# A change to a kernel

A Trainium2 kernel in raw Bass. Each change is traced through the code before it is run; then its result is given, and at the end why.

## The inputs

From the reference program:

~~~python
D_MODEL = 1024
BATCH = 1
SEQ = 512
DEPTH = 2
CHUNK = 64
N_MIXERS = 2
N_A = (DEPTH + 1) // 2
N_B = DEPTH // 2
D_RNN = D_MODEL
RG_BLOCKS = 4
RG_BW = D_RNN // RG_BLOCKS
CONV_W = 4
RG_C = 8.0
SB_HEADS = 16
SB_HEAD_DIM = D_MODEL // SB_HEADS
Q_BLOCK = 128
D_FF = int(math.ceil(8 * D_MODEL / 3 / 256) * 256)
RMS_EPS = 1e-6
GRID_W = 64
HEAD_DIM = 64
BLOCK = 128
A_HEADS = 8
A_KV = 2
B_HEADS = 8
B_KV = 2
WINDOW = 128
C_HEADS = 16
NA_ROWS = 8
NA_COLS = 16
MEM_LEN = 256
M_HEADS = 4
M_HEAD_DIM = 128
MEM_W = M_HEADS * M_HEAD_DIM
REL_BUCKETS = 32
REL_MAX_DIST = 128
ROPE_THETA = 10000.0
EPS = 1e-6
MIX_EVEN = A_HEADS * HEAD_DIM + B_HEADS * HEAD_DIM + MEM_W
MIX_ODD = C_HEADS * HEAD_DIM + MEM_W
SPLIT_EVEN = [A_HEADS * HEAD_DIM, A_KV * HEAD_DIM, A_KV * HEAD_DIM,
              B_HEADS * HEAD_DIM, B_KV * HEAD_DIM, B_KV * HEAD_DIM,
              MEM_W, MIX_EVEN]
IN_EVEN = sum(SPLIT_EVEN)
IN_ODD = sum(SPLIT_ODD)
N_EVEN = (DEPTH + 1) // 2
def setup_inputs(seed=0):
    out = dict(first_inputs(seed))
    for name, value in second_inputs(seed + 1).items():
        if name != "x":
            out[name + "_2"] = value
    return out
def setup_inputs(seed=0):
    import zlib
    import numpy as np
    out = dict(_drawn_inputs(seed))
    spreads = {}
    factors = {'norm_mix_g': 3.058,
     'norm_ffn_g': 2.798,
     'a_b_r': 8.0,
     'a_b_i': 8.0,
     'final_g': 2.829,
     'norm_gain_2': 5.211,
     'mem_norm_gain_2': 8.0,
     'q_norm_a_2': 8.0,
     'k_norm_a_2': 8.0,
     'sink_b_2': 8.0,
     'rel_bias_2': 3.503}
    for name, (base, spread) in spreads.items():
        noise = np.random.default_rng([zlib.crc32(name.encode()), seed]).standard_normal(out[name].shape)
        drawn = base * np.exp(spread * noise) if base else spread * noise
        out[name] = __import__('jax').numpy.asarray(drawn.astype(out[name].dtype))
    for name, factor in factors.items():
        out[name] = (out[name] * factor).astype(out[name].dtype)
    return out
~~~

## The kernel

This version passes the check below. Parts that the changes do not touch are left out, as marked.

~~~python
import math
from contextlib import ExitStack
import numpy as np
import concourse.bass as bass
from concourse import mybir
ACT = mybir.ActivationFunctionType
ALU = mybir.AluOpType
AX = mybir.AxisListType
F32 = mybir.dt.float32
F32R = mybir.dt.float32r
P = 128
S = 512
D = 1024
KD = D // P
FF = 2816
FFA, FFB = 12, 10
MIXC = 12
DH = 64
MEM = 256
RB = 4
EPS = 1e-6
NEG = -1e30
RPW = 63
GRID = 64
GR = S // GRID
BW = 384
VEC = {}
# ... lines 28 to 34 stand in the diff
STREAM = [("mem", 8, 16), ("rg_in", 8, 16), ("rg_out", 8, 8),
# ... lines 36 to 47 left out
def wait(eng, sem, value):
    if not isinstance(value, int) or value > 0:
        eng.wait_ge(sem, value)
STICK, GQA, WIN, MEMA, NBR = "stick", "gqa", "win", "mem", "nbr"
SEGS = [("stick", STICK, 8), ("gqa", GQA, 4), ("win", WIN, 4), ("mem0", MEMA, 2), ("nbr", NBR, 8), ("mem1", MEMA, 2)]
STEP0, OUT0, IN0, NRM0 = {}, {}, {}, {}
_g = _o = _i = _r = 0
for _s, _kind, _n in SEGS:
    STEP0[_s], OUT0[_s], IN0[_s], NRM0[_s] = _g, _o, _i, _r
    _g += 8 * _n
# ... lines 58 to 63 stand in the diff
NORMS = {n: i for i, n in enumerate(("mem", "mix0", "ffn0", "mix1", "ffn1", "final", "even", "odd", "final2"))}
SQUARES = {n: 8 * (i if i < NORMS["even"] else i - 1) for n, i in NORMS.items()}
# ... lines 66 to 69 left out
EVEN_PUMP = [(3, 2), (5, 2), (7, 2), (9, 4), (13, 2), (15, 2), (17, 2), (19, 1)]
EVEN_KIND = {0: "ka", 1: "v", 9: "kb", 10: "v"}
# ... lines 72 to 85 left out
def program(nc, a):
    with ExitStack() as ctx:
        def sb(name, shape, dt=F32):
            return ctx.enter_context(nc.sbuf_tensor(name, shape, dt))
        def sem(name):
            return ctx.enter_context(nc.semaphore(name))
        def dram(name, shape):
            return nc.dram_tensor(name, shape, F32, kind="Internal").ap()
        X = sb("X", [P, KD, S])
        Hh = sb("Hh", [P, KD, S], F32R)
        Hl = sb("Hl", [P, KD, S], F32R)
        Yh = sb("Yh", [P, MIXC, S], F32R)
        Yl = sb("Yl", [P, MIXC, S], F32R)
# ... lines 99 to 101 left out
        vec = sb("vec", [P, NVEC])
        ident = sb("ident", [P, P])
        ones = sb("ones", [P, P])
        sq = sb("sq", [P, 2, S])
        acc = sb("acc", [P, S])
        rstd = sb("rstd", [P, S])
        warm = sb("warm", [P, 1])
# ... lines 109 to 124 stand in the diff
        memHh = Yh[:, 8:12, :].rearrange("p a b -> p (a b)").rearrange("p (m s) -> p m s", s=MEM)
        memHl = Yl[:, 8:12, :].rearrange("p a b -> p (a b)").rearrange("p (m s) -> p m s", s=MEM)
        xp, xc, gr, gi = part(0, 2, 516), part(1032, 2, S), part(2056, 2, S), part(3080, 2, S)
# ... lines 128 to 147 stand in the diff
        d_rel = dram("d_rel", (8, S))
        w_in = [sem("w_in0"), sem("w_in1")]
        w_hi, w_lo = sem("w_hi"), sem("w_lo")
        w_used = sem("w_used")
        taken = sem("taken")
        mem_in = sem("mem_in")
        c_in, x_in, rope_in, rel_in = sem("c_in"), sem("x_in"), sem("rope_in"), sem("rel_in")
        sq_ok, acc_ok = sem("sq_ok"), sem("acc_ok")
        ms_ok, std_ok, rc_ok, rs_ok, bc_ok = (sem(n) for n in ("ms_ok", "std_ok", "rc_ok", "rs_ok", "bc_ok"))
        sg_ok, sg2_ok, acc2_ok = sem("sg_ok"), sem("sg2_ok"), sem("acc2_ok")
# ... lines 158 to 163 stand in the diff
        yh_ok, y_ok = sem("yh_ok"), sem("y_ok")
        lam_e, lam_ok, dv = sem("lam_e"), sem("lam_ok"), sem("dv")
        xe_ok, ge_ok, xc_ok, ri_mm = sem("xe_ok"), sem("ge_ok"), sem("xc_ok"), sem("ri_mm")
        ri_ok, at_ok, m2_ok, mult_ok = sem("ri_ok"), sem("at_ok"), sem("m2_ok"), sem("mult_ok")
        yr_ok, wri_in, a_ok, pad_ok = sem("yr_ok"), sem("wri_in"), sem("a_ok"), sem("pad_ok")
        t_s, t_nm, t_e, t_p, t_t, t_pt = (sem(n) for n in ("t_s", "t_nm", "t_e", "t_p", "t_t", "t_pt"))
        t_in, t_nr = sem("t_in"), sem("t_nr")
        t_av = sem("t_av")
        v_tp, v_ok = sem("v_tp"), sem("v_ok")
        sb_ok, yt_ok = sem("sb_ok"), sem("yt_ok")
        one_ok = sem("one_ok")
        qa_ms, qa_std, qa_rc, qa_rs, qa_bc, qa_qn, qa_sw, qa_t, q_ok = (
            sem(n) for n in ("qa_ms", "qa_std", "qa_rc", "qa_rs", "qa_bc", "qa_qn", "qa_sw", "qa_t", "q_ok"))
# ... lines 177 to 182 left out
        def v_col(name, i=0):
            return vec[:, VEC[name] + i:VEC[name] + i + 1]
        @block.sync
        def _(sp):
# ... lines 187 to 191 left out
            for name, kc, n in STREAM:
# ... lines 193 to 197 left out
                if u0 == 0:
                    sp.dma_start(X[:, :, :], a["x"]).then_inc(x_in, 16)
# ... lines 200 to 202 left out
            for m in range(KD):
                sp.wait_ge(xf_ok, 8 + m + 1)
                sp.dma_start(a["out"][m], X[:, m, :]).then_inc(fin, 16)
            sp.wait_ge(fin, 16 * KD)
# ... lines 207 to 213 stand in the diff
                layer, is_v, m = i // 8, (i // 4) % 2, i % 4
                if is_v:
                    pool.wait_ge(v_ok, i - 3 if i < 8 else i - 7)
                else:
                    pool.wait_ge(taken, i + 1)
                if is_v:
                    dst, src = d_memv[layer, :, :, m * P:(m + 1) * P], memO[:, i % 4, :].rearrange("p (c d) -> p c d", c=2)
                else:
                    dst, src = d_memk[layer, :, m, :], memO[:, i % 4, :]
# ... lines 223 to 234 left out
            pool.wait_ge(q_ok, 5)
            for i in range(4):
                if i >= 2:
                    pool.wait_ge(sb_ok, 8 * (i - 1))
# ... lines 239 to 252 stand in the diff
                    pool.dma_start(En[16 * r:16 * r + 16, hp, :].rearrange("p (k c) -> p k c", k=8), rows)\
                        .then_inc(en_in[hp], 16)
            def mask_bias(i, hp):
                pool.wait_ge(en_in[hp], 128 * i + 128)
                pool.wait_ge(sb_ok, 8 * i + (28 + 4 * hp))
                e3 = En[:, hp, :].rearrange("p (k c) -> p k c", k=8)
                for lo, hi, off in ((16, 48, 0), (0, 48, 32), (0, 32, 80)):
                    w = hi - lo
                    n = w // 16
                    pool.tensor_tensor(Em[:, hp, 8 * off:8 * (off + w)].rearrange("p (n k c) -> p n k c", n=n, k=8),
                                       e3[:, :, lo:hi].rearrange("p k (n c) -> p n k c", n=n),
                                       nmask[:, off:off + w].rearrange("p (n c) -> p n c", n=n).unsqueeze(2)
# ... lines 265 to 272 stand in the diff
                for hp in range(2):
# ... lines 274 to 280 stand in the diff
                hi, lo = Wh[:, slot, k * P:(k + 1) * P], Wl[:, slot, k * P:(k + 1) * P]
                pe.matmul(bank[:, 0:n], hi, rh[:, k, :], start=(k == 0), stop=False)
                pe.matmul(bank[:, 0:n], hi, rl[:, k, :], start=False, stop=False)
                return pe.matmul(bank[:, 0:n], lo, rh[:, k, :], start=False, stop=(k == kc - 1))
            def unit(u, slot, bank, kc=KD, rh=Hh, rl=Hl, n=S, ready=None, after=None):
                pe.wait_ge(w_lo, u + 1)
                for k in range(kc):
                    if ready:
                        pe.wait_ge(ready[0], ready[1] + k + 1)
                    mm = products(slot, bank, k, kc, rh, rl, n)
                    if k == kc - 1:
                        mm.then_inc(w_used, 1)
# ... lines 293 to 296 left out
                unit(u + 1, 1, banks[1], after=(3, lambda: spread(norm)))
# ... lines 298 to 304 stand in the diff
                if not later:
                    spread(name, n)
            def spread(name, n=S, diag=rstd, bank=ps[6]):
                for c in range(n // P):
                    pe.wait_ge(rs_ok, ROOTS[name] + c + 1)
                    mm = pe.matmul(bank[:, c * P:(c + 1) * P], ones[:, :], diag[:, c * P:(c + 1) * P],
# ... lines 311 to 336 left out
            def transpose_v(vt, n):
                for c in range(n):
                    mm = pe.transpose(ps[7][:, c * P:(c + 1) * P], vt[:, c * P:(c + 1) * P], ident[:, :])
# ... lines 340 to 363 stand in the diff
                cs = key_chunks(kind, j % 4)
                for n in range(len(cs)):
                    mm = pe.transpose(ps[4 + j % 2][:, n * P:(n + 1) * P], Pb[:, j % 4, n * P:(n + 1) * P], ident[:, :])
                mm.then_inc(t_t, 1)
            def values(g, par, h, o):
                pe.wait_ge(t_pt, g + 1)
                wait(pe, yt_ok, o)
# ... lines 371 to 449 left out
            def pairs8(seg, kind, name, nu, nv0):
                g0, o0, ub, tb = STEP0[seg], OUT0[seg], UNIT0[name], TAKEN0[name]
                pe.wait_ge(taken, tb)
                first_units(ub, ps, "mix1" if kind == STICK else "odd")
                plain_units(name, 2, 1)
                def pair(i, par, first, last):
                    n_pump = (0 if kind == STICK else 1) if last else nu
# ... lines 457 to 468 stand in the diff
                            turn(kind, g - 2, (j - 2) % 8)
# ... lines 470 to 502 left out
            def two_mean_squares():
                mean_square("final", later=True)
                pe.wait_ge(acc2_ok, KD)
                for c in range(4):
                    mm = pe.matmul(ps[7][:, c:c + 1], sg[:, c * P:(c + 1) * P], ones[:, 0:1], start=True, stop=True)
                mm.then_inc(ms_ok, 1)
            ub, tb = UNIT0["even_in"], TAKEN0["even_in"]
# ... lines 510 to 516 stand in the diff
                pe.wait_ge(qa_rs, r + 1)
                for c in range(4):
                    mm = pe.matmul(ps[7][:, c * P:(c + 1) * P], rstd[:, c * P:(c + 1) * P], ident[:, :],
                                   start=True, stop=True)
                mm.then_inc(qa_bc, 1)
# ... lines 522 to 529 left out
            pe.wait_ge(r_ok, SCALES["even"])
# ... lines 531 to 533 left out
            spread("even")
            head_spread(0)
# ... lines 536 to 542 stand in the diff
            swap_halves(1)
            for i in range(8):
                kind = GQA if i < 4 else WIN
                first, nu = EVEN_PUMP[i]
# ... lines 547 to 561 stand in the diff
                    if i < 3 and j == 4:
                        head_mean(i + 3)
                    if i < 3 and j == 5:
# ... lines 565 to 574 stand in the diff
            values_pair(WIN, g - 1, 1, OUT0["gqa"] + 7, 1, 18)
            mem_heads("mem0", "even_in", 20)
# ... lines 577 to 582 left out
        def _(act):
# ... lines 584 to 662 left out
            def copy_t(kind, g, j):
# ... lines 664 to 666 left out
                act.activation(PT[:, j // 4, :].rearrange("p (c q) -> p c q", c=4)[:, cs[0]:cs[0] + n, b * P:(b + 1) * P],
                               ps[4 + j % 2][:, 0:n * P].rearrange("p (c q) -> p c q", c=n), ACT.Copy).then_inc(t_pt, 1)
            def y_hi(o, chunk):
                act.wait_ge(yt_ok, o + 1)
                act.activation(Yh[:, chunk, :], yt[:, :], ACT.Copy).then_inc(yh_ok, 1)
            def copy_v(nv, par):
                act.wait_ge(v_tp, nv)
                act.activation(Vn[:, par, :], ps[7][:, :], ACT.Copy).then_inc(v_ok, 1)
# ... lines 675 to 681 stand in the diff
            root("mem", MEM)
            split(2, 0, KD)
            row_scale("mem", rm, n=MEM)
            def store_v(i):
                act.wait_ge(v_tp, (i - 3) if i < 8 else (i - 7))
                wait(act, m_st[i % 4], 16 * (i // 4))
                act.activation(memO[:, i % 4, :], ps[7][:, 0:MEM], ACT.Copy).then_inc(v_ok, 1)
# ... lines 689 to 723 left out
            for n in range(RB):
# ... lines 725 to 734 left out
                for t in range(4):
                    act.wait_ge(ri_mm, 4 * n + t + 1)
                    act.activation((gr, gi)[t // 2][:, t % 2, :], ps[4 + t][:, :], ACT.Sigmoid,
                                   bias=v_col(("b_r", "b_i")[t // 2], 2 * n + t % 2)).then_inc(ri_ok, 1)
            rg_decay(RB - 1)
# ... lines 740 to 746 stand in the diff
                    act.activation(sg[:, :], gx[:, :], ACT.Tanh).then_inc(th_ok, 1)
# ... lines 748 to 760 stand in the diff
                        g = 8 * i + (g0 + j)
                        exps(kind, g, j)
                        if not (first and j < 2):
                            jj = (j - 2) % 8
                            if jj % 4 == 0:
                                wait(act, t_av, 2 * i + (g0 // 4 + jj // 4 - 1))
# ... lines 767 to 773 left out
                        for q in range(n_pump):
                            slot = (nu * par + 3 + q) % 2
# ... lines 776 to 782 stand in the diff
                    pair(2 * it + 2, 0, False, False)
# ... lines 784 to 787 left out
            def mem_heads(seg, name, first_q, y0):
                g0, o0 = STEP0[seg], OUT0[seg]
# ... lines 790 to 824 left out
            def head_root(r):
                act.wait_ge(qa_ms, r + 1)
                act.activation(root_col[:, 0, :], ps[7][:, 0:8], ACT.Sqrt, bias=v_col("eps")).then_inc(qa_std, 1)
            ub, tb = UNIT0["even_in"], TAKEN0["even_in"]
# ... lines 829 to 832 left out
            head_root(0)
# ... lines 834 to 839 stand in the diff
                o = OUT0["gqa"] + i
                for j in range(8):
                    g = STEP0["gqa"] + 8 * i + j
                    exps(kind, g, j, i - 4)
                    if i > 0 or j >= 2:
                        jj = (j - 2) % 8
                        if jj % 4 == 0:
                            act.wait_ge(t_av, (g - 2) // 4 - 1)
# ... lines 848 to 852 left out
                    if i < 3 and j == 4:
# ... lines 854 to 865 stand in the diff
            split(ub + 21, 1, KD)
            y_hi(OUT0["mem0"] - 1, 7)
# ... lines 868 to 876 left out
        def _(dve):
# ... lines 878 to 997 left out
                    dve.tensor_scalar(stat[:, 1, j:j + 1], stat[:, 0, j:j + 1], v_col("sink", 2 * i + j // 4), -1.0,
                                      ALU.max, ALU.mult).then_inc(t_nm, 1)
# ... lines 1000 to 1034 left out
            def y_lo(chunk, count):
                dve.wait_ge(yh_ok, count)
# ... lines 1037 to 1043 stand in the diff
                chunk_lo(memHl[:, m, :], memX[:, m, :], v_col("memg", m), memHh[:, m, :], m + 1)
                add_square("mem", m, MEM)
# ... lines 1046 to 1136 left out
            rg_scan(RB - 1)
# ... lines 1138 to 1171 stand in the diff
            def pairs8(seg, kind, name, nu, y0, tags):
                g0, o0, ub, tb = STEP0[seg], OUT0[seg], UNIT0[name], TAKEN0[name]
                norm = "mix1" if kind == STICK else "odd"
# ... lines 1175 to 1184 stand in the diff
                        g = 8 * i + (g0 + j)
                        if kind == NBR and j % 4 == 0:
# ... lines 1187 to 1196 left out
                        for q in range(n_pump):
# ... lines 1198 to 1205 stand in the diff
                    pair(2 * it + 2, 0, False, False)
                pair(7, 1, False, True)
                after_exp(seg, kind, g0 + 63, 7)
            def mem_heads(seg, name, first_q, y0):
                g0, o0, ub = STEP0[seg], OUT0[seg], UNIT0[name]
# ... lines 1211 to 1217 stand in the diff
                    for j in range(8):
# ... lines 1219 to 1228 left out
                        for q in range(2):
                            u = ub + first_q + 4 + 2 * i + q
# ... lines 1231 to 1237 stand in the diff
                mixed(MEMA, g0 // 4 + 4, TAKEN0[name] + first_q + 8, y0 + 11)
                y_lo(11, y0 + 12)
            dve.memset(rest[:, S:S + 1], 1.0).then_inc(one_ok, 1)
# ... lines 1241 to 1264 left out
            def head_inverse(r):
# ... lines 1266 to 1268 left out
                dve.tensor_copy(rstd[:, :].rearrange("p (n d) -> p n d", d=DH),
                                root_col[:, 1, :].unsqueeze(2).to_broadcast([P, 8, DH])).then_inc(qa_rs, 1)
# ... lines 1271 to 1277 stand in the diff
                dve.tensor_tensor(ht[:, 1, :], ht[:, 0, :], rope_c, ALU.mult).then_inc(qa_t, 1)
                dve.wait_ge(qa_sw, r + 1)
# ... lines 1280 to 1292 stand in the diff
            take("ka", ub, 0)
            take("v", ub + 1, 1)
            dve.wait_ge(rel_mm, 1)
            dve.tensor_tensor(relv, ps[7][0:8, :], band, ALU.add).then_inc(rel_ok, 1)
            split(ub + 3, 1, KD)
# ... lines 1298 to 1311 stand in the diff
                first, nu = EVEN_PUMP[i]
                for j in range(8):
# ... lines 1314 to 1321 left out
                        head_inverse(i + 2)
# ... lines 1323 to 1329 stand in the diff
                        mixed(kp, STEP0["gqa"] // 4 + 2 * i, tb + gate + 1, y0 + i - 1)
                    if j == 4 and i > 0:
                        y_lo(i - 1, y0 + i)
                    for q in range(nu):
                        u = first + q
# ... lines 1335 to 1342 stand in the diff
            y_lo(7, y0 + 8)
            mem_heads("mem0", "even_in", 20, y0)
# ... lines 1345 to 1352 left out
def tables():
    f = np.float32
    p, c = np.arange(P)[:, None], np.arange(P)[None, :]
# ... lines 1356 to 1362 stand in the diff
    pos = np.arange(S)
    rope = np.zeros((P, 2, S), f)
# ... lines 1365 to 1377 left out
    for g, lo, hi in ((0, 16, 48), (1, 0, 48), (3, 0, 32)):
# ... lines 1379 to 1384 left out
def kernel(**inputs):
# ... lines 1386 to 1393 left out
        return np.stack(parts, axis=1).reshape((-1,) + parts[0].shape[1:])
# ... lines 1395 to 1398 left out
    for layer in range(2):
# ... lines 1400 to 1402 left out
    even = [4, 5, 0, 1, 16, 2, 17, 3, 18, 10, 11, 6, 19, 7, 20, 8, 21, 9, 22, 23, 12, 13, 14, 15, 24, 25, 26, 27]
# ... lines 1404 to 1412 left out
    for layer in range(2):
# ... lines 1414 to 1419 stand in the diff
        return v.T.reshape(-1, P, v.shape[0]).transpose(1, 0, 2)
    arrays["x"], arrays["mem"] = transposed(x["x"][0]), transposed(x["mem_2"][0])
# ... lines 1422 to 1424 left out
    vec = {"mix0": cols(x["norm_mix_g"][0]), "mix1": cols(x["norm_mix_g"][1]), "ffn0": cols(x["norm_ffn_g"][0]),
           "ffn1": cols(x["norm_ffn_g"][1]), "final": cols(x["final_g"]), "even": cols(x["norm_gain_2"][0]),
           "odd": cols(x["norm_gain_2"][1]), "memg": cols(x["mem_norm_gain_2"]), "final2": cols(x["final_norm_gain_2"]),
# ... lines 1428 to 1434 stand in the diff
    arrays["rel"] = x["rel_bias_2"]
    arrays["rpb"] = np.pad(x["rpb_c_2"][0], ((0, 0), (0, 0), (16, 16)))
    nc = _bacc.Bacc("TRN2", target_bir_lowering=False, num_devices=1)
    dram, ins = {}, {}
    for name, v in arrays.items():
        ins["in_" + name] = np.ascontiguousarray(v)
        dram[name] = nc.dram_tensor("in_" + name, ins["in_" + name].shape, F32, kind="ExternalInput").ap()
    dram["out"] = nc.dram_tensor("out_t", (KD, P, S), F32, kind="ExternalOutput").ap()
# ... lines 1443 to 1445 left out
~~~

## The check

Each version is built for the chip and then run in the instruction-level simulator with its race detector on. The run must end, and the outputs must be finite and agree with the reference within bounds. A version can fail by a data race, a semaphore race, a deadlock, NaN or inf, wrong values, a read of memory that it has not written, or a refusal by the build. The simulator fills memory that was never written with NaN and refuses most reads of bytes that still belong to an earlier tile.

## Change 1, to the kernel above

~~~diff
--- before.py
+++ after.py
@@ -28,7 +28,7 @@
 _at = 0
 for _name, _n in (("mix0", 8), ("mix1", 8), ("ffn0", 8), ("ffn1", 8), ("final", 8), ("even", 8), ("odd", 8),
                   ("memg", 8), ("final2", 8), ("conv_w", 32), ("conv_b", 8), ("b_r", 8), ("b_i", 8),
-                  ("lam", 8), ("qn", 1), ("kn", 1), ("sink", 8), ("eps", 1)):
+                  ("lam", 8), ("qn", 1), ("kn", 1), ("sink", 8), ("eps", 1), ("blk", 2)):
     VEC[_name] = _at
     _at += _n
 NVEC = _at
@@ -58,6 +58,7 @@
     _o += _n * (2 if _kind == MEMA else 1)
     _i += 8 * _n * (2 if _kind == STICK else 1)
     _r += 8 * _n * {STICK: 0, WIN: 2}.get(_kind, 1)
+STACK0 = {"stick": 0, "even": 16, "nbr": 26}
 TAKEN0 = {"mem": 0, "sb_qkv": 16, "even_in": 40, "odd_in": 68}
 Y0 = {"rg": 0, "ffn0": 8, "sb": 30, "ffn1": 38, "even": 60, "odd": 72}
 X0 = {n: 8 * i for i, n in enumerate(("rg_out", "down0a", "down0b", "sb_out", "down1a", "down1b", "even_out", "odd_out"))}
@@ -109,16 +110,16 @@
         root_col = sb("root_col", [P, 2, 8])
         gx = sb("gx", [P, S])
         rt = sb("rt", [P, S])
-        rm = sb("rm", [P, MEM])
+        QS = sb("QS", [P, 4, S], F32R)
         gfe = sb("gfe", [P, KD])
         ht = sb("ht", [P, 2, S])
         sg = sb("sg", [P, S])
-        consts = sb("consts", [P, 3, P])
+        consts = sb("consts", [P, 2, P])
         tri_free = sb("tri_free", [P, S])
-        nmask = sb("nmask", [P, 112])
         stat = sb("stat", [P, 5, 8])
-        scr = sb("scr", [P, 12864])
-        blk_mean, swap, below = consts[:, 0, :], consts[:, 1, :], consts[:, 2, :]
+        scr = sb("scr", [P, 11392])
+        swap, below = consts[:, 0, :], consts[:, 1, :]
+        blk_mean = vec[:, VEC["blk"]:VEC["blk"] + 2]
         def part(off, n, w):
             return scr[:, off:off + n * w].rearrange("p (n w) -> p n w", n=n)
         memX, memV, memO = part(0, KD, MEM), part(2048, 2, MEM), part(2560, 4, MEM)
@@ -128,20 +129,28 @@
         ga, gt, ge, hs, yr = part(4104, 2, S), part(5128, 2, S), part(6152, 2, S), part(7176, 2, S), part(8200, 2, S)
         wri = scr[:, 9224:10248].rearrange("p (g k n) -> p g k n", g=2, k=2)
         a2, lt = part(10248, 2, S), part(11272, 8, 8)
-        QT, KT, VT, Vn = part(0, 2, S), part(1024, 2, S), part(2048, 2, S), part(3072, 2, S)
-        Pb = part(4096, 4, S)
-        PT = part(6144, 2, 4 * S)
-        KT2 = part(10240, 2, S)
-        ropes = part(11264, 2, S)
+        rm = scr[:, 3584:3584 + MEM]
+        QN, KN, VT, Vn = scr[:, 0:S], scr[:, S:2 * S], scr[:, 2 * S:3 * S], part(1536, 2, S)
+        Pb = part(2560, 4, S)
+        PT = part(4608, 2, 4 * S)
+        ropes = part(8704, 2, S)
         rope_c, rope_s = ropes[:, 0, :], ropes[:, 1, :]
-        beta, keep = part(10240, 2, S), part(11264, 2, S)
-        rest = scr[:, 12288:12288 + S + 1]
-        Ew = part(11264, 4, BW)
-        En = part(10240, 2, BW)
-        Em = part(10240 + 2 * BW, 2, 8 * 112)
-        memKa, memVa = part(1024, 4, MEM), part(2048, 2, S)
+        beta, keep = part(8704, 2, S), part(9728, 2, S)
+        rest = scr[:, 10752:10752 + S + 1]
+        Ew = part(9728, 4, BW)
+        En = part(8704, 2, BW)
+        Em = part(8704 + 2 * BW, 2, 8 * 112)
+        nmask = scr[:, 11264:11264 + 112]
+        QM = part(8704, 4, S)
+        memKa, memVa = part(0, 4, MEM), part(1024, 2, S)
         onehot, rel = PT[0:32, 0, 0:S], PT[0:32, 0, S:S + 8]
         band, relv = PT[0:8, 0, 2 * S:3 * S], PT[0:8, 0, 3 * S:4 * S]
+        def k_hi(par, h):
+            return Yh[:, 8 + 2 * par + h, :]
+        def k_lo(par, h):
+            return Yl[:, 8 + 2 * par + h, :]
+        def halves(h):
+            return slice(64 * h, 64 * h + 64), slice(64 - 64 * h, 128 - 64 * h)
         yt, xr = acc, gx
         ps = [ctx.enter_context(nc.psum_tensor(f"ps{i}", [P, S], F32)) for i in range(8)]
         d_memk, d_memv = dram("d_memk", (2, P, 4, MEM)), dram("d_memv", (2, P, 2, S))
@@ -158,6 +167,7 @@
         prod_ok = sem("prod_ok")
         hh_ok, h_ok, r_ok = sem("hh_ok"), sem("h_ok"), sem("r_ok")
         xr_ok, gfe_ok, th_ok = sem("xr_ok"), sem("gfe_ok"), sem("th_ok")
+        hi_ok, s_ok, nm_in = sem("hi_ok"), sem("s_ok"), sem("nm_in")
         s_gate, gs_ok, qs_ok = sem("s_gate"), sem("gs_ok"), sem("qs_ok")
         x_ok, xf_ok = sem("x_ok"), sem("xf_ok")
         s_silu, s_prod = sem("s_silu"), sem("s_prod")
@@ -207,7 +217,7 @@
         @block.gpsimd
         def _(pool):
             for dst, src in ((vec[:, :], "vec"), (ident[:, :], "ident"), (ones[:, :], "ones"),
-                             (consts[:, :, :], "consts"), (tri_free[:, :], "tri_free"), (nmask[:, :], "nmask")):
+                             (consts[:, :, :], "consts"), (tri_free[:, :], "tri_free")):
                 pool.dma_start(dst, a[src]).then_inc(c_in, 16)
             pool.dma_start(scr[:, 9224:10248], a["wri"][0]).then_inc(wri_in, 16)
             for i in range(16):
@@ -239,14 +249,15 @@
                 for h in range(2):
                     row = bass.AP(d_rel.tensor, (2 * i + h) * S, [[1, P], [1, BW]])
                     pool.dma_start(Ew[:, 2 * (i % 2) + h, :], row).then_inc(ew_in[i % 2], 16)
-            def load_mem(layer, seg, n_v):
-                pool.wait_ge(t_s, STEP0[seg])
+            def load_mem(layer, stacked, heads, n_v):
+                pool.wait_ge(s_ok, stacked)
+                pool.wait_ge(t_av, heads)
                 pool.wait_ge(v_ok, n_v)
                 for s in m_st:
                     pool.wait_ge(s, 64)
                 pool.dma_start(memKa, d_memk[layer]).then_inc(m_in, 16)
                 pool.dma_start(memVa, d_memv[layer]).then_inc(m_in, 16)
-            load_mem(0, "win", 8 + 8 + 2)
+            load_mem(0, STACK0["nbr"], STEP0["win"] // 4, 8 + 8 + 2)
             def load_bias(head, hp):
                 for r in range(8):
                     rows = bass.AP(a["rpb"].tensor, head * (15 * RPW) + r * RPW, [[1, 16], [RPW, 8], [1, 48]])
@@ -265,8 +276,10 @@
                                        .to_broadcast([P, n, 8, 16]), ALU.add).then_inc(em_ok, 1)
             pool.wait_ge(sb_ok, 32)
             pool.wait_ge(t_s, STEP0["nbr"])
+            pool.dma_start(nmask, a["nmask"]).then_inc(nm_in, 16)
             for hp in range(2):
                 load_bias(hp, hp)
+            pool.wait_ge(nm_in, 16)
             for hp in range(2):
                 mask_bias(0, hp)
             with pool.Fori(1, 8) as i:
@@ -274,7 +287,7 @@
                     pool.wait_ge(em_ok, 6 * i + (3 * hp - 3))
                     load_bias(2 * i + hp, hp)
                     mask_bias(i, hp)
-            load_mem(1, "mem1", 8 + 8 + 2 + 8)
+            load_mem(1, STACK0["nbr"] + 16, STEP0["nbr"] // 4 + 14, 8 + 8 + 2 + 8)
         @block.tensor
         def _(pe):
             def products(slot, bank, k, kc, rh, rl, n, first_k=0):
@@ -298,7 +311,7 @@
             def mean_square(name, n=S, later=False):
                 pe.wait_ge(acc_ok, SQUARES[name] + 8)
                 if NORMS[name] == 0:
-                    pe.wait_ge(c_in, 6 * 16)
+                    pe.wait_ge(c_in, 5 * 16)
                 for c in range(n // P):
                     mm = pe.matmul(ps[6][:, c:c + 1], acc[:, c * P:(c + 1) * P], ones[:, 0:1], start=True, stop=True)
                 mm.then_inc(ms_ok, 1)
@@ -340,24 +353,22 @@
                 mm.then_inc(v_tp, 1)
             def scores(kind, g, par, j, grp=0):
                 h, b = j // 4, j % 4
-                lo, hi = 64 * h, 64 * h + 64
                 bank = ps[2 + j % 2]
                 if kind == WIN and g >= STEP0["win"] + 2:
                     pe.wait_ge(sb_ok, g - STEP0["win"] - 1)
                 else:
                     wait(pe, t_e, g - 1)
+                if kind == MEMA:
+                    m = 2 * par + h
+                    pe.matmul(bank[:, 0:MEM], QM[:, m, b * P:(b + 1) * P], memKa[:, m, :], start=True, stop=True)\
+                        .then_inc(t_s, 1)
+                    return
                 cs = key_chunks(kind, b)
                 k0, k1 = cs[0] * P, (cs[-1] + 1) * P
-                if kind in (STICK, NBR):
-                    lhs, rhs, out = QT[lo:hi, par, :], KT[lo:hi, par, k0:k1], bank[:, 0:k1 - k0]
-                elif kind == GQA:
-                    lhs, rhs, out = QT[lo:hi, par, :], KT[lo:hi, grp, :], bank[:, :]
-                elif kind == WIN:
-                    lhs, rhs, out = QT[lo:hi, par, :], KT2[lo:hi, grp, k0:k1], bank[:, 0:k1 - k0]
-                else:
-                    m = 2 * par + h
-                    lhs, rhs, out = (QT, KT2)[par][:, h, :], memKa[:, m, :], bank[:, 0:MEM]
-                pe.matmul(out, lhs[:, b * P:(b + 1) * P], rhs, start=True, stop=True).then_inc(t_s, 1)
+                kpar, kh = {GQA: (0, grp), WIN: (1, grp)}.get(kind, (par, h))
+                q = QS[:, 2 * par + h, b * P:(b + 1) * P]
+                pe.matmul(bank[:, 0:k1 - k0], q, k_hi(kpar, kh)[:, k0:k1], start=True, stop=False)
+                pe.matmul(bank[:, 0:k1 - k0], q, k_lo(kpar, kh)[:, k0:k1], start=False, stop=True).then_inc(t_s, 1)
             def turn(kind, g, j):
                 pe.wait_ge(t_p, g + 1)
                 wait(pe, t_pt, g - 1)
@@ -457,12 +468,12 @@
                     for j in range(8):
                         g = 8 * i + (g0 + j)
                         if j == 0:
-                            pe.wait_ge(taken, nu * i + (tb + 2))
+                            pe.wait_ge(s_ok, 2 * i + (STACK0[seg] + 2))
                         scores(kind, g, par, j)
                         if j == 1:
                             pe.wait_ge(taken, nu * i + (tb + 3))
                             wait(pe, v_ok, i + nv0)
-                            transpose_v(VT[:, par, :], 4)
+                            transpose_v(VT, 4)
                         if n_pump:
                             pump(j, n_pump, nu * i + (ub + 3), nu * i + (tb + 3), (nu * par + 3) % 2)
                         if not (first and j < 2):
@@ -510,7 +521,7 @@
             def head_mean(n):
                 pe.wait_ge(qs_ok, n)
                 for c in range(4):
-                    mm = pe.matmul(ps[7][:, 2 * c:2 * c + 2], sq[:, 0, c * P:(c + 1) * P], blk_mean[:, 0:P:DH],
+                    mm = pe.matmul(ps[7][:, 2 * c:2 * c + 2], sq[:, 0, c * P:(c + 1) * P], blk_mean,
                                    start=True, stop=True)
                 mm.then_inc(qa_ms, 1)
             def head_spread(r):
@@ -536,7 +547,7 @@
             plain_units("even_in", 2, 1)
             swap_halves(0)
             pe.wait_ge(q_ok, 1)
-            transpose_v(VT[:, 0, :], 4)
+            transpose_v(VT, 4)
             pe.wait_ge(v_ok, 17)
             head_mean(2)
             head_spread(1)
@@ -547,15 +558,13 @@
                 for j in range(8):
                     g = STEP0["gqa"] + 8 * i + j
                     o = OUT0["gqa"] + i
-                    if j == 0 and i < 4:
-                        pe.wait_ge(q_ok, i + 2)
-                    if j == 0 and i >= 4:
-                        pe.wait_ge(taken, tb + (12 if i == 4 else EVEN_PUMP[i - 1][0] + 1))
+                    if j == 0:
+                        pe.wait_ge(s_ok, STACK0["even"] + i + (2 if i < 4 else 3))
                     scores(kind, g, i % 2, j, (i % 4) // 2)
                     if i == 4 and j == 1:
                         pe.wait_ge(taken, tb + 11)
                         pe.wait_ge(q_ok, 5)
-                        transpose_v(VT[:, 1, :], 4)
+                        transpose_v(VT, 4)
                     pump(j, nu, ub + first, tb + first, first % 2)
                     if i > 0 or j >= 2:
                         turn(kind if j >= 2 else (GQA if i <= 4 else WIN), g - 2, (j - 2) % 8)
@@ -565,10 +574,10 @@
                         head_spread(i + 2)
                     if i < 3 and j == 6:
                         swap_halves(i + 2)
+                    if i == 1 and j == 2:
+                        pe.wait_ge(xf_ok, KD)
                     if j == 2 and i > 0:
                         values_pair(GQA if i <= 4 else WIN, g - 3, (i - 1) % 2, o - 1, ((i - 1) % 4) // 2, 17 if i <= 4 else 18)
-                    if i == 1 and j == 2:
-                        pe.wait_ge(xf_ok, KD)
             g = STEP0["mem0"]
             turn(WIN, g - 2, 6)
             turn(WIN, g - 1, 7)
@@ -675,7 +684,7 @@
             split(0, 0, KD)
             split(1, 1, KD)
             act.wait_ge(mem_in, 16)
-            act.wait_ge(c_in, 6 * 16)
+            act.wait_ge(c_in, 5 * 16)
             for m in range(KD):
                 chunk_hi(memHh[:, m, :], memX[:, m, :], v_col("memg", m))
                 square("mem", m, memX[:, m, :], MEM)
@@ -740,7 +749,18 @@
             rg_hi(RB - 1)
             out_proj("rg_out", "ffn0")
             ffn(0, "mix1")
-            def take(tag, t, o=0):
+            def q_high(par):
+                for h in range(2):
+                    own, _ = halves(h)
+                    ins = act.activation(QS[own, 2 * par + h, :], QN[own, :], ACT.Copy)
+                ins.then_inc(hi_ok, 1)
+            def k_high(par):
+                for h in range(2):
+                    own, other = halves(h)
+                    act.activation(k_hi(par, h)[own, :], KN[own, :], ACT.Copy)
+                    ins = act.activation(k_hi(par, h)[other, :], KN[own, :], ACT.Copy)
+                ins.then_inc(hi_ok, 1)
+            def take(tag, t, o=0, par=0):
                 if tag == "gate":
                     act.wait_ge(taken, t)
                     wait(act, yt_ok, o)
@@ -748,13 +768,21 @@
                 elif tag in ("ka", "qa"):
                     act.wait_ge(taken, t)
                     act.activation(sq[:, 0, :], sq[:, 1, :], ACT.Square).then_inc(qs_ok, 1)
+                elif tag in ("q", "qn", "qw"):
+                    act.wait_ge(taken, t)
+                    q_high(par)
+                elif tag in ("k", "kn", "kb"):
+                    act.wait_ge(taken, t)
+                    k_high(par)
             def pairs8(seg, kind, name, nu, nv0, tags, y0):
                 g0, o0, ub, tb = STEP0[seg], OUT0[seg], UNIT0[name], TAKEN0[name]
                 norm = "mix1" if kind == STICK else "odd"
                 root(norm)
                 split(ub + 2, 0, KD)
                 row_scale(norm)
+                take(tags[0], tb + 1)
                 split(ub + 3, 1, KD)
+                take(tags[1], tb + 2)
                 def pair(i, par, first, last):
                     n_pump = (0 if kind == STICK else 1) if last else nu
                     for j in range(8):
@@ -776,7 +804,7 @@
                             if 8 * q // n_pump == j:
                                 split(nu * i + (ub + 3 + q + 1), 1 - slot, KD)
                             if (8 * q + 7) // n_pump == j:
-                                take("gate" if last else tags[q], nu * i + (tb + 3 + q + 1), i + o0)
+                                take("gate" if last else tags[q], nu * i + (tb + 3 + q + 1), i + o0, 1 - par)
                 pair(0, 0, True, False)
                 with act.Fori(0, 3) as it:
                     pair(2 * it + 1, 1, False, False)
@@ -834,6 +862,10 @@
             take("qa", tb + 3)
             copy_v(17, 0)
             head_root(1)
+            act.wait_ge(q_ok, 1)
+            k_high(0)
+            act.wait_ge(q_ok, 2)
+            q_high(0)
             for i in range(8):
                 kind = GQA if i < 4 else WIN
                 first, nu = EVEN_PUMP[i]
@@ -854,12 +886,15 @@
                         head_root(i + 2)
                     if j == 3 and i > 0:
                         y_hi(o - 1, i - 1)
+                    if i < 3 and j == 7:
+                        act.wait_ge(q_ok, i + 3)
+                        q_high((i + 1) % 2)
                     for q in range(nu):
                         u = first + q
                         if 8 * q // nu == j:
                             split(ub + u + 1, (u + 1) % 2, KD)
                         if (8 * q + 7) // nu == j:
-                            take(EVEN_KIND[u], tb + u + 1, o)
+                            take(EVEN_KIND[u], tb + u + 1, o, 1 if EVEN_KIND[u] == "kb" else (i + 1) % 2)
             g = STEP0["mem0"]
             copy_t(WIN, g - 2, 6)
             copy_t(WIN, g - 1, 7)
@@ -1037,7 +1072,7 @@
                 dve.tensor_tensor(Yl[:, chunk, :], yt[:, :], Yh[:, chunk, :].bitcast(F32), ALU.subtract).then_inc(y_ok, 1)
             split(0, 0, KD)
             split(1, 1, KD)
-            dve.wait_ge(c_in, 6 * 16)
+            dve.wait_ge(c_in, 5 * 16)
             dve.tensor_tensor(gfe[:, :], vec[:, VEC["final"]:VEC["final"] + 8], vec[:, VEC["even"]:VEC["even"] + 8],
                               ALU.mult).then_inc(gfe_ok, 1)
             for m in range(KD):
@@ -1138,34 +1173,52 @@
             rg_lo(RB - 1)
             out_proj("rg_out", "ffn0")
             ffn(0, "mix1")
-            def take(tag, u, slot, par=0, prior=0):
+            def q_low(n, par):
+                dve.wait_ge(hi_ok, n)
+                for h in range(2):
+                    own, other = halves(h)
+                    ins = dve.tensor_tensor(QS[other, 2 * par + h, :], QN[own, :], QS[own, 2 * par + h, :].bitcast(F32),
+                                            ALU.subtract)
+                ins.then_inc(s_ok, 1)
+            def k_low(n, par):
+                dve.wait_ge(hi_ok, n)
+                for h in range(2):
+                    own, other = halves(h)
+                    for rows in (own, other):
+                        ins = dve.tensor_tensor(k_lo(par, h)[rows, :], KN[own, :], k_hi(par, h)[own, :].bitcast(F32),
+                                                ALU.subtract)
+                ins.then_inc(s_ok, 1)
+            def take(tag, u, slot, prior=0):
                 dve.wait_ge(w_used, u + 1)
                 bank = ps[slot][:, :]
                 if tag == "gate":
                     wait(dve, sg_ok, prior)
                     dve.scalar_tensor_tensor(gx[:, :], bank, 0.5, rt[:, :], ALU.mult, ALU.mult).then_inc(taken, 1)
-                elif tag in ("q", "k", "v"):
-                    dst = {"q": QT, "k": KT, "v": VT}[tag][:, par, :]
-                    dve.tensor_tensor(dst, bank, rt[:, :], ALU.mult).then_inc(taken, 1)
+                elif tag in ("q", "k"):
+                    wait(dve, s_ok, prior)
+                    dve.tensor_tensor(QN if tag == "q" else KN, bank, rt[:, :], ALU.mult).then_inc(taken, 1)
+                elif tag == "v":
+                    wait(dve, v_tp, prior)
+                    dve.tensor_tensor(VT, bank, rt[:, :], ALU.mult).then_inc(taken, 1)
                 elif tag == "qw":
-                    dve.tensor_tensor(QT[:, par, :].rearrange("p (b q) -> p b q", b=4),
+                    wait(dve, s_ok, prior)
+                    dve.tensor_tensor(QN.rearrange("p (b q) -> p b q", b=4),
                                       bank.rearrange("p (b q) -> p b q", b=4)[:, :, ::-1],
                                       rt[:, :].rearrange("p (b q) -> p b q", b=4)[:, :, ::-1], ALU.mult).then_inc(taken, 1)
                 elif tag in ("kn", "vn"):
-                    dve.tensor_tensor((KT if tag == "kn" else VT)[:, par, :].rearrange("p (g r c) -> p g r c", g=4, r=GR),
+                    wait(dve, s_ok if tag == "kn" else v_tp, prior)
+                    dve.tensor_tensor((KN if tag == "kn" else VT).rearrange("p (g r c) -> p g r c", g=4, r=GR),
                                       bank.rearrange("p (r g c) -> p g r c", g=4, r=GR),
                                       rt[:, :].rearrange("p (r g c) -> p g r c", g=4, r=GR), ALU.mult).then_inc(taken, 1)
                 elif tag == "qn":
-                    dve.tensor_tensor(QT[:, par, :].rearrange("p (g r c) -> p g r c", g=4, r=GR),
+                    wait(dve, s_ok, prior)
+                    dve.tensor_tensor(QN.rearrange("p (g r c) -> p g r c", g=4, r=GR),
                                       bank.rearrange("p (r g c) -> p g r c", g=4, r=GR)[:, :, ::-1, ::-1],
                                       rt[:, :].rearrange("p (r g c) -> p g r c", g=4, r=GR)[:, :, ::-1, ::-1],
                                       ALU.mult).then_inc(taken, 1)
                 elif tag == "kb":
-                    for grp in range(2):
-                        rows = slice(64 * grp, 64 * grp + 64)
-                        for h in range(2):
-                            ins = dve.tensor_tensor(KT2[64 * h:64 * h + 64, grp, :], ps[slot][rows, :], rt[rows, :], ALU.mult)
-                    ins.then_inc(taken, 1)
+                    wait(dve, s_ok, prior)
+                    dve.tensor_tensor(KN, bank, rt[:, :], ALU.mult).then_inc(taken, 1)
                 elif tag in ("ka", "qa"):
                     wait(dve, qa_qn, prior)
                     dve.tensor_tensor(sq[:, 1, :], bank, rt[:, :], ALU.mult).then_inc(taken, 1)
@@ -1175,10 +1228,13 @@
                 inverse_root(norm)
                 split(ub + 2, 0, KD)
                 dve.wait_ge(r_ok, SCALES[norm])
-                take(tags[0], ub, 0)
-                take(tags[1], ub + 1, 1)
+                base, vb = STACK0[seg], 8 if kind == STICK else 18
+                take(tags[0], ub, 0, base)
+                take(tags[1], ub + 1, 1, base)
                 split(ub + 3, 1, KD)
-                take(tags[2], ub + 2, 0)
+                q_low(base + 1, 0)
+                k_low(base + 2, 0)
+                take(tags[2], ub + 2, 0, vb)
                 def pair(i, par, first, last):
                     n_pump = (0 if kind == STICK else 1) if last else nu
                     for j in range(8):
@@ -1198,8 +1254,12 @@
                             slot = (nu * par + 3 + q) % 2
                             if 8 * q // n_pump == j:
                                 split(nu * i + (ub + 3 + q + 1), 1 - slot, KD)
+                            if not last and q < 2 and (8 * q + 7) // n_pump + 1 == j:
+                                (q_low, k_low)[q](2 * i + (base + 3 + q), 1 - par)
                             if (8 * q + 7) // n_pump == j:
-                                take("gate" if last else tags[q], nu * i + (ub + 3 + q), slot, 1 - par, i + (o0 - OUT0["gqa"]))
+                                tag = "gate" if last else tags[q]
+                                prior = {"v": i + (vb + 1), "vn": i + (vb + 1), "gate": i + (o0 - OUT0["gqa"])}
+                                take(tag, nu * i + (ub + 3 + q), slot, prior.get(tag, 2 * i + (base + 2)))
                 pair(0, 0, True, False)
                 with dve.Fori(0, 3) as it:
                     pair(2 * it + 1, 1, False, False)
@@ -1211,7 +1271,8 @@
                 for q in range(4):
                     u = ub + first_q + q
                     dve.wait_ge(w_used, u + 1)
-                    dve.tensor_tensor((QT, KT2)[q // 2][:, q % 2, :], ps[u % 2][:, :], rt[:, :], ALU.mult).then_inc(taken, 1)
+                    dve.wait_ge(sb_ok, 32 if seg == "mem0" else 96)
+                    dve.tensor_tensor(QM[:, q, :], ps[u % 2][:, :], rt[:, :], ALU.mult).then_inc(taken, 1)
                     if q < 3:
                         split(u + 2, u % 2, KD)
                 for i in range(2):
@@ -1231,7 +1292,7 @@
                             if 4 * q == j:
                                 split(u + 1, (u + 1) % 2, kc_of(u + 1))
                             if 4 * q + 3 == j:
-                                take("gate", u, u % 2, 0, o0 + 2 * i + q - OUT0["gqa"])
+                                take("gate", u, u % 2, o0 + 2 * i + q - OUT0["gqa"])
                 split(u + 2, u % 2, kc_of(u + 2))
                 after_exp(seg, MEMA, g0 + 15, 7)
                 y_lo(10, y0 + 11)
@@ -1271,7 +1332,7 @@
             def normalize(r, gain):
                 dve.wait_ge(qa_bc, r + 1)
                 dve.scalar_tensor_tensor(ht[:, 0, :], sq[:, 1, :], v_col(gain), ps[7][:, :], ALU.mult, ALU.mult).then_inc(qa_qn, 1)
-            def rotate(r, par):
+            def rotate(r):
                 if r == 0:
                     dve.wait_ge(rope_in, 16)
                 dve.wait_ge(qa_qn, r + 1)
@@ -1280,13 +1341,8 @@
                 dve.tensor_tensor(rstd[:, :], ps[7][:, :], rope_s, ALU.mult).then_inc(qa_t, 1)
                 dve.wait_ge(qa_t, 2 * r + 2)
                 if r:
-                    dve.tensor_tensor(QT[:, par, :], ht[:, 1, :], rstd[:, :], ALU.add).then_inc(q_ok, 1)
-                    return
-                for grp in range(2):
-                    rows = slice(64 * grp, 64 * grp + 64)
-                    for h in range(2):
-                        ins = dve.tensor_tensor(KT[64 * h:64 * h + 64, grp, :], ht[rows, 1, :], rstd[rows, :], ALU.add)
-                ins.then_inc(q_ok, 1)
+                    dve.wait_ge(s_ok, STACK0["even"] + r - 1)
+                dve.tensor_tensor(QN if r else KN, ht[:, 1, :], rstd[:, :], ALU.add).then_inc(q_ok, 1)
             ub, tb, y0 = UNIT0["even_in"], TAKEN0["even_in"], Y0["even"]
             split(ub + 2, 0, KD)
             dve.wait_ge(r_ok, SCALES["even"])
@@ -1298,14 +1354,13 @@
             dve.wait_ge(bc_ok, NORMS["even"] + 1)
             head_inverse(0)
             normalize(0, "kn")
-            take("qa", ub + 2, 0, 0, 1)
-            rotate(0, 0)
-            for m in range(KD):
-                dve.scalar_tensor_tensor(X[:, m, :], X[:, m, :], v_col("final", m), ps[6][:, :],
-                                         ALU.mult, ALU.mult).then_inc(xf_ok, 1)
+            take("qa", ub + 2, 0, 1)
+            rotate(0)
             head_inverse(1)
             normalize(1, "qn")
-            rotate(1, 0)
+            k_low(STACK0["even"] + 1, 0)
+            rotate(1)
+            q_low(STACK0["even"] + 2, 0)
             for i in range(8):
                 kind = GQA if i < 4 else WIN
                 seg = kind
@@ -1323,7 +1378,10 @@
                     if i < 3 and j == 5:
                         normalize(i + 2, "qn")
                     if i < 3 and j == 6:
-                        rotate(i + 2, (i + 1) % 2)
+                        rotate(i + 2)
+                    if i == 0:
+                        dve.scalar_tensor_tensor(X[:, j, :], X[:, j, :], v_col("final", j), ps[6][:, :],
+                                                 ALU.mult, ALU.mult).then_inc(xf_ok, 1)
                     if j == 3 and i > 0:
                         kp = GQA if i <= 4 else WIN
                         gate = EVEN_PUMP[i - 1][0] + EVEN_PUMP[i - 1][1] - 1
@@ -1335,8 +1393,14 @@
                         if 8 * q // nu == j:
                             split(ub + u + 1, (u + 1) % 2, KD)
                         if (8 * q + 7) // nu == j:
-                            take(EVEN_KIND[u], ub + u, u % 2, 1 if EVEN_KIND[u] == "v" else (i + 1) % 2,
-                                 i + 2 if EVEN_KIND[u] == "qa" else i)
+                            prior = {"qa": i + 2, "gate": i, "v": 17, "kb": STACK0["even"] + 5}
+                            take(EVEN_KIND[u], ub + u, u % 2, prior.get(EVEN_KIND[u], STACK0["even"] + i + 3))
+                        if EVEN_KIND[u] == "kb" and j == 2:
+                            k_low(STACK0["even"] + 6, 1)
+                        if EVEN_KIND[u] == "qw" and (8 * q + 7) // nu + 1 == j:
+                            q_low(STACK0["even"] + i + 4, (i + 1) % 2)
+                    if i < 3 and j == 7:
+                        q_low(STACK0["even"] + i + 3, (i + 1) % 2)
             after_exp("win", WIN, STEP0["mem0"] - 1, 7)
             split(ub + 21, 1, KD)
             mixed(WIN, STEP0["mem0"] // 4, tb + 20, y0 + 7)
@@ -1356,7 +1420,8 @@
     t = {"ident": np.eye(P, dtype=f), "ones": np.ones((P, P), f)}
     blk = np.where(p // DH == c // DH, f(1.0 / DH), f(0))
     swp = (p == (c ^ 16)).astype(f)
-    t["consts"] = np.stack([blk, swp, (c < p).astype(f)], axis=1)
+    t["blk"] = blk[:, 0:P:DH]
+    t["consts"] = np.stack([swp, (c < p).astype(f)], axis=1)
     t["tri_free"] = np.concatenate([np.zeros((P, S - P), f), (c >= p).astype(f)], axis=1)
     j = np.arange(16)
     freq = np.power(f(10000.0), -j.astype(f) / f(16)).astype(f)
@@ -1414,6 +1479,7 @@
         for k, part_ in zip((f"gu{layer}a", f"gu{layer}b", f"down{layer}a", f"down{layer}b"), ffn[layer]):
             by_name[k] = part_
     arrays = dict(tables())
+    blk = arrays.pop("blk")
     for kc in (KD, FFA, FFB):
         arrays[f"w{kc}"] = np.concatenate([by_name[name] for name, k, _ in STREAM if k == kc])
     def transposed(v):
@@ -1428,7 +1494,7 @@
            "conv_w": cols(x["a_conv_w"][0]), "conv_b": cols(x["a_conv_b"][0]), "b_r": cols(x["a_b_r"][0]),
            "b_i": cols(x["a_b_i"][0]), "lam": cols(x["a_lambda"][0]), "qn": twice(x["q_norm_a_2"][0]),
            "kn": twice(x["k_norm_a_2"][0]), "sink": np.broadcast_to(x["sink_b_2"][0], (P, 8)),
-           "eps": np.full((P, 1), EPS, np.float32)}
+           "eps": np.full((P, 1), EPS, np.float32), "blk": blk}
     arrays["vec"] = np.concatenate([vec[k] for k in VEC], axis=1)
     ri = np.stack([x["a_w_r"][0], x["a_w_i"][0]], axis=1)
     arrays["wri"] = ri.reshape(RB, 2, 2, P, 256).transpose(0, 3, 1, 2, 4).reshape(RB, P, 1024)
~~~

### Trace

1. The hunks, in order.
 - `vec` gains `blk` (2 columns), and `STACK0` = 0/16/26 is new.
 - `rm` and `nmask` move into `scr`. `QS` [P,4,512] F32R is added, `consts` drops to 2 planes, and `scr` shrinks to 11392.
 - The stage buffers get new offsets: `QN`, `KN`, `VT`, `Vn`, `Pb`, `PT`, `ropes`, `beta`, `keep`, `rest`, `Ew`, `En`, `Em`, `QM`, `memKa`, `memVa`. K planes go into `Yh`/`Yl` chunks 8..11.
 - Semaphores `hi_ok`, `s_ok`, `nm_in` are added, and `c_in` totals become 80.
 - Pool: `load_mem` gets new waits, and `nmask` loads late.
 - PE: scores other than the memory heads' become two F32R matmuls, `VT` is single, `s_ok` waits appear, and the `xf_ok` wait moves up.
 - ACT: `q_high`/`k_high`.
 - DVE: `q_low`/`k_low`, WAR waits in `take`, `QM` takes, `rotate` into `QN`/`KN`, and X scaling moves into loop i=0.
 - Host: `blk` goes through `vec`.

2. Space. In words: X, Hh, Hl are 12288 and Yh, Yl are 12288. The weight buffers (lines 99 to 101) are left out; two planes and a staging buffer of 2x1536 each would be 9216. vec is 149. ident+ones 256, sq 1024, acc+rstd 1024, warm 1, root_col 16, gx+rt 1024, QS 2048, gfe 8, ht 1024, sg 512, consts 256, tri_free 512, stat 40, scr 11392. The sum is 53078 words = 212312 bytes against about 212,800 usable. Growth over the passing version is 2048+2-256-128-112-1472 = 82 words, 328 bytes. About 500 bytes remain for padding. It fits on that assumption, narrowly.

3. Layout of `scr`. QN 0..512, KN ..1024, VT ..1536, Vn ..2560, Pb ..4608, PT 4608..8704, ropes/beta 8704..9728, keep 9728..10752, rest 10752..11265. Ew 9728..11264, En 8704..9472, Em 9472..11264, nmask 11264..11376, QM 8704..10752. The older `lt` ends at 11336. All of it lies inside 11392.

4. Does `nmask` hit `rest`? Column 11264 is shared with the memset one. The DMA waits `t_s >= STEP0["nbr"]` = 144 and `sb_ok >= 32`; `rest` belongs to stick, steps 0..63. The Pool reads follow `nm_in >= 16`. Closed.

5. `rm` at 3584..3840 lies past `memO` (2560..3584) but under `gi` (3080..4104). ACT writes `gi` only after `ri_mm`. The recurrent stage follows the memory takes in DVE order, so `rm` has been read by then.

6. Do the `s_ok` and `hi_ok` counts agree? Stick: 2 at the start and 2 in each of 7 pairs, 16. Even: k_low 17, q_low 18; i=0,1,2 give 19,20,21. At i=3, kb waits `STACK0+6` = 22 and qw waits `STACK0+7` = 23; i=4,5,6 give 24,25,26. Nbr: 26+16 = 42. ACT issues k_high then q_high, one per head, then kb and qw: the same order. PE waits 18,19,20,21 for i=0..3 and 23..26 for i=4..7. Every count matches.

7. `rotate(r)` waits `s_ok >= 16+r-1`. For r=2 that is 17, while head 0's `QN` is read by the q_low that makes 18. Is the write early? It runs at i=0, j=6. PE's score at j=0 waited for `s_ok` 18, and DVE's statistics for the preceding steps depend on those scores. For r=3 the score at i=1 waited for 19, for r=4 it waited for 20. The weak constant is covered through PE.

8. `QN` in pairs: at i=0 the q take waits base+2, both initial lows. A middle trip i=3 waits base+8, which is pair 3's own q and k lows. The last refill, i=6, waits base+14. With nu=3, the q take is at j=2 and its low at j=3; k at 5 and 6. With nu=4: 1/2 and 3/4. DVE reads `QN` after `hi_ok`, ACT after `taken`, and `taken` after the write, so read-after-write on DVE is carried by a semaphore, as the Trainium skill (the VectorE page) requires when it says the DRAIN does not protect it.

9. Are planes overwritten while scored? During pair i ACT writes parity 1-par, last scored in pair i-1. ACT has already executed `exps` of all eight steps of i-1. In gqa, q_high at i, j=7 writes `(i+1)%2`, used by head i-1. Key planes 8,9 stay for gqa and 10,11 are written for win at i=3. Y chunks 8..11 receive memory outputs only after the win scores. Sb_out takes only 8 chunks.

10. `VT` single: stick's first v take waits v_tp 8, pair i waits 9+i; PE's `transpose_v` in pair i is number 9+i. Even's second v waits 17, nbr starts from 18. Apart from stick's first 8, which is the total of the memory transposes, each count is the transpose that last read it.

11. `load_mem(0)` overwrites QN, KN, VT and Vn[0]. It waits `s_ok` 26, `t_av` 96/4 = 24 (all gqa values, the users of Vn[0]) and `v_ok` 18. Win reads Vn[1] at 2048..2560, outside memVa 1024..2048. `load_mem(1)` waits 42, 36+14 = 50 (pair 6, the last user of Vn[0]) and 26. Pair 7 uses Vn[1]. Both loads are ordered.

12. `QM` over Ew for mem0: `sb_ok` 32 ends win. Over Em/En for mem1: 32+64 = 96. Pool's En load for nbr waits `t_s` 144, after all mem0 scores.

13. Moved X scaling: DVE reads `ps[6]` through i=0, j=7. Does PE write bank 6 meanwhile? The i=0 body has scores in banks 2 and 3, pump, turns in 4 and 5, and head work in 7. The first values are at i=1, j=2, and `pe.wait_ge(xf_ok, KD)` now stands before them. The eight increments are all in i=0, with no wait on that PE step, so no cycle.

14. Deadlock at the even start: ACT does head_root(1), then waits `q_ok` 1; DVE has done rotate(0). DVE k_low needs hi_ok 17, ACT gives it; ACT then waits `q_ok` 2 from rotate(1), which needs only PE's swap. In pairs, ACT take waits on `taken` at j after its exps(j), while DVE's low is at j+1. Progress holds.

15. Arithmetic: QS holds qh in one half and ql in the other; k_hi repeats kh in both halves and k_lo repeats kl. The two matmuls sum (qh+ql)(kh+kl) over K=128, first with start=True. Both operands are F32R. GQA's grp selects rows 64*grp of KN, as `k_high` copies them. The low subtraction reads two SBUF inputs from the same start partition, so the quadrant hazard on the skill's VectorE page does not arise.

16. `blk[:, 0:P:DH]` is (128,2), popped before `vec` is built, and it stands last in VEC: the column order agrees. `c_in` 5x16 matches five DMAs.

17. Rope load lines are left out; `ropes` now lies on `beta` rather than `keep`. Its wait cannot be read. The relative table loads onto PT also need stick to be finished.

18. Forecast: no printed line gives a fault. The riskiest access is the DMA into `memVa`/`memKa` over live buffers, closed by `pool.wait_ge(t_av, heads)` and `pool.wait_ge(s_ok, stacked)`. Remaining doubt is the unseen rope wait and the few hundred spare bytes.

Verdict before the run: it passes the check (chance of passing: 76 in 100).

### Result

The version passed the check.

## Why change 1 passed

A near version deadlocked:

~~~text
DeadlockException: Deadlock detected!
simulate(): machine quiescent with 17 timeline(s) still parked — deadlock:
  core 0 I-12128: parked on SemWait { wait: SyncWait { sync_type: semaphore, id: 128, ant_name: Some("hi_ok"), wait_mode: sem_ge_imm, wait_value: Some(19), wait_reg: None }, receive_overhead_ns: 7 }
  core 0 I-14291: parked on SemWait { wait: SyncWait { sync_type: semaphore, id: 103, ant_name: Some("w_lo"), wait_mode: sem_ge_reg, wait_value: None, wait_reg: Some("SP_tmp_428") }, receive_overhead_ns: 0 }
[cut]
~~~

From that version to this one:

~~~diff
--- before.py
+++ after.py
@@ -887,4 +887,7 @@
                     if j == 3 and i > 0:
                         y_hi(o - 1, i - 1)
+                    if i < 3 and j == 7:
+                        act.wait_ge(q_ok, i + 3)
+                        q_high((i + 1) % 2)
                     for q in range(nu):
                         u = first + q
@@ -893,7 +896,4 @@
                         if (8 * q + 7) // nu == j:
                             take(EVEN_KIND[u], tb + u + 1, o, 1 if EVEN_KIND[u] == "kb" else (i + 1) % 2)
-                    if i < 3 and j == 7:
-                        act.wait_ge(q_ok, i + 3)
-                        q_high((i + 1) % 2)
             g = STEP0["mem0"]
             copy_t(WIN, g - 2, 6)
@@ -1383,6 +1383,4 @@
                         dve.scalar_tensor_tensor(X[:, j, :], X[:, j, :], v_col("final", j), ps[6][:, :],
                                                  ALU.mult, ALU.mult).then_inc(xf_ok, 1)
-                    if i < 3 and j == 7:
-                        q_low(STACK0["even"] + i + 3, (i + 1) % 2)
                     if j == 3 and i > 0:
                         kp = GQA if i <= 4 else WIN
@@ -1402,4 +1400,6 @@
                         if EVEN_KIND[u] == "qw" and (8 * q + 7) // nu + 1 == j:
                             q_low(STACK0["even"] + i + 4, (i + 1) % 2)
+                    if i < 3 and j == 7:
+                        q_low(STACK0["even"] + i + 3, (i + 1) % 2)
             after_exp("win", WIN, STEP0["mem0"] - 1, 7)
             split(ub + 21, 1, KD)
~~~

The easiest place to break is step `j == 7` of heads 0 to 2, where ACT and DVE feed each other twice.

With `q = nu - 1`, `(8 * q + 7) // nu` is 7, so a `take` always falls there. DVE's `take` raises `taken`, and ACT's `take` waits for it. ACT's `q_high` raises `hi_ok`, and DVE's `q_low` waits for it.

This version lets ACT run `q_high((i + 1) % 2)` before its `take`. It needs only `q_ok >= i + 3`, raised by DVE's `rotate(i + 2)` at `j == 6`. DVE runs its `take` before `q_low(STACK0["even"] + i + 3, ...)`. Neither engine waits on something placed behind the other's wait.

The near version had both orders reversed. DVE stood in `q_low` before the `take` that raises `taken`, and ACT stood in `take` before `q_high`. The parked wait on `hi_ok` for 19 is `16 + 0 + 3`, so head 0's exchange. The wait on `w_lo` compares with register `SP_tmp_428`, so by that name it is likely SP's weight stream, held up behind the stopped engines; the printed part of the message names no ACT wait. `EVEN_KIND[4]` is not printed, but DVE's line `gate = EVEN_PUMP[i - 1][0] + EVEN_PUMP[i - 1][1] - 1` gives 4 for head 0, so ACT's `take` there is the gate branch, which begins with `act.wait_ge(taken, t)`.

The rule, from the code and message: two in-order instruction streams may not each wait for an increment that stands behind the other's wait.

On a chip. No chip run of this version is shown, and a pass in the simulator leaves that open.

The trace in hindsight. The pass was called on steps 6 to 16, mainly the recounts in 6, 8, 10 and 11. Step 14 is incomplete: it tests the start of the even segment and the `pairs8` loops, but not the exchange at `j == 7` of heads 0 to 2, where the near run deadlocked. Step 18 names the memory DMA as the riskiest access instead. Step 10 does not test the first even `take("v", ub + 1, 1)`, whose `prior` is 0. Step 2 rested on a guessed 9216 words for left-out buffers, step 13 on left-out bank use by the values, and step 17 left the rope load open. The result settles, for the simulator, that the allocation fits and that the rope load and the bank 6 move raise no fault.

To carry over. When a high/low split adds a second two-way exchange between ACT and DVE beside an existing `taken` handshake, write out both engines' order inside the same step and check that the two engines do not each wait for an increment that stands behind the other's wait; matching totals do not show this.
